# A change to a kernel

A Trainium2 kernel in raw Bass. Each change is traced through the code before it is run; then its result is given, and at the end why.

## The inputs

From the reference program:

~~~python
D_MODEL = 1024
BATCH = 1
SEQ = 1024
DEPTH = 2
GRID_W = 64
CTX_LEN = 256
N_EVEN = (DEPTH + 1) // 2
N_ODD = DEPTH // 2
RET_HEADS = 4
RET_DK = 128
RET_DV = 128
RET_CHUNK = 128
CONV_CH = D_MODEL // 2
CONV_WIDTH = 31
MLA_HEADS = 8
MLA_Q_LORA = D_MODEL // 2
MLA_KV_LORA = D_MODEL // 4
MLA_NOPE = 128
MLA_ROPE = 64
MLA_V = 128
MLA_QK = MLA_NOPE + MLA_ROPE
ATTN_BLOCK = 128
N_EXPERTS = 16
EC_CAPACITY_FACTOR = 2
EXPERT_FF = 1024
ROPE_BASE = 10000.0
EPS = 1e-6
A_QK = RET_HEADS * RET_DK
A_V = RET_HEADS * RET_DV
EVEN_SPLIT = (A_QK, 2 * A_QK, 2 * A_QK + A_V, 2 * A_QK + 2 * A_V, 2 * A_QK + 3 * A_V, 2 * A_QK + 3 * A_V + CONV_CH)
EVEN_IN = 2 * A_QK + 3 * A_V + 2 * CONV_CH
EVEN_MIX = A_V + CONV_CH
ODD_SPLIT = (MLA_Q_LORA, MLA_Q_LORA + MLA_KV_LORA)
ODD_IN = MLA_Q_LORA + MLA_KV_LORA + MLA_ROPE
ODD_MIX = MLA_HEADS * MLA_V
kernel_name = "hybrid_retention_conv_mla_ecmoe_dit"
~~~

The reference program's inputs, by name, type and shape:

~~~text
x: float32 [1, 1024, 1024]
c: float32 [1, 1024]
ctx: float32 [1, 256, 1024]
c_ctx: float32 [1024]
mod_w: float32 [2, 1024, 6144]
mod_b: float32 [2, 6144]
norm1_g: float32 [2, 1024]
norm2_g: float32 [2, 1024]
ev_w_in: float32 [1, 1024, 3584]
ret_decay_f: float32 [1, 4]
ret_decay_b: float32 [1, 4]
ret_gn_g: float32 [1, 512]
conv_w: float32 [1, 31, 512]
conv_b: float32 [1, 512]
conv_ln_g: float32 [1, 512]
conv_ln_b: float32 [1, 512]
ev_w_out: float32 [1, 1024, 1024]
od_w_in: float32 [1, 1024, 832]
mla_q_a_g: float32 [1, 512]
mla_kv_a_g: float32 [1, 256]
mla_w_uq: float32 [1, 512, 1536]
mla_w_ukv: float32 [1, 256, 2048]
mla_qk_g_q: float32 [1, 192]
mla_qk_g_k: float32 [1, 192]
od_w_out: float32 [1, 1024, 1024]
router_w: float32 [2, 1024, 16]
moe_w_gate: float32 [2, 16, 1024, 1024]
moe_w_up: float32 [2, 16, 1024, 1024]
moe_w_down: float32 [2, 16, 1024, 1024]
~~~

## The kernel

This version passes the check below. Parts that the changes do not touch are left out, as marked.

~~~python
from contextlib import ExitStack
import concourse.bass as bass
from concourse import mybir
F32 = mybir.dt.float32
F32R = mybir.dt.float32r
U32 = mybir.dt.uint32
ALU = mybir.AluOpType
ACT = mybir.ActivationFunctionType
AX = mybir.AxisListType
P = 128
D = 1024
KD = D // P
SEQ = 1024
CTX = 256
XT = SEQ // P
# ... lines 16 to 19 left out
BANK = 512
# ... lines 21 to 38 left out
ROPE = 64
QKD = NOPE + ROPE
QL = 512
KVL = 256
KEYT = NT
NE = 16
# ... lines 45 to 50 left out
PIECES = 6
HALVES = 2 * PIECES
# ... lines 53 to 56 left out
class Signals:
    def __init__(self, nc, stage):
        self.nc, self.stage, self.held = nc, stage, []
    def __call__(self, name):
        s = self.nc.alloc_semaphore(self.stage + "_" + name)
# ... lines 62 to 74 left out
        self.ring, self.at = ring, at
# ... lines 76 to 148 left out
        self.at = {(kind, n): i for i, (n, kind, _) in enumerate(self.pieces)}
# ... lines 150 to 164 left out
def front(nc, io, g, conv):
    with ExitStack() as st:
        tile = tiles_of(nc, st, "fr")
        sem = Signals(nc, "fr")
        f = Front()
        at = nc.sbuf_base
# ... lines 171 to 177 left out
        raw = [tile(f"raw{b}", [P, 4 * BANK]) for b in range(2)]
# ... lines 179 to 193 left out
        raw_in, x_in, cs_in = sem.pair("raw_in"), sem.pair("x_in"), sem.pair("cs_in")
# ... lines 195 to 202 left out
        hi_set, lo_set, half_free = sem("hi_set"), sem("lo_set"), sem("half_free")
# ... lines 204 to 221 left out
        with nc.Block() as block:
            @block.sync
            def _(sp):
# ... lines 225 to 236 left out
                def load_raw(i):
                    n, kind, _ = f.pieces[i]
                    if i >= 2:
                        last, last_kind, _ = f.pieces[i - 2]
                        if last_kind == "w":
                            sp.wait_ge(lo_set, last + 1)
# ... lines 243 to 248 left out
                    sp.dma_start(raw[i % 2][:, :], src).then_inc(raw_in[i % 2], 16)
# ... lines 250 to 325 left out
            def _(pe):
# ... lines 327 to 337 left out
                def products(s, b):
# ... lines 339 to 345 left out
                    elif t == 0:
                        pe.wait_ge(lo_set, m + 1)
# ... lines 348 to 359 left out
                    for i, (k, n) in enumerate(order):
                        if s == 0 and i == 8:
                            pe.wait_ge(lo_set, m + 1)
# ... lines 363 to 400 left out
                for s in range(f.STEPS):
# ... lines 402 to 406 left out
                    if 0 <= j < f.MODS:
                        i = f.at["mod", j]
                        pe.wait_ge(raw_in[i % 2], f.arrived("mod", j)[1])
# ... lines 410 to 413 left out
            def _(act):
# ... lines 415 to 421 left out
                def high_w(m):
                    b, n = f.arrived("w", m)
                    act.wait_ge(raw_in[b], n)
                    if m >= 3:
                        c, half = divmod(m - 3, 2)
                        if half:
                            act.wait_ge(prod, NT * (c + 1))
                        else:
                            act.wait_ge(half_free, c + 1)
                    nc.scalar.copy(whi[m % 3][:, :, :], slot(b)).then_inc(hi_set, 1)
                def high_h(t):
                    act.wait_ge(h_turned, t + 2)
                    nc.scalar.copy(hh[t][:, :, :], g.psum[:, 0:2, :].rearrange("p a (k n) -> p (a k) n", n=P)).then_inc(hh_set, 1)
                def evacuate(s):
# ... lines 436 to 453 left out
                    if c == 3:
                        nc.scalar.activation(dst, src, ACT.Copy, scale=HD ** -0.5).then_inc(evac, 1)
                    elif c < 5:
                        nc.scalar.copy(dst, src).then_inc(evac, 1)
                    else:
                        nc.scalar.activation(dst, src, ACT.Silu).then_inc(evac, 1)
                def copy_turned(s):
# ... lines 461 to 466 left out
                    else:
                        if s - 2 in QK:
                            act.wait_ge(turned_out[s % 2], stored(QK, s - 2))
                        nc.scalar.copy(turned_to[s % 2], g.psum[:, 5 + s % 2, :]).then_inc(turn_copied, 1)
# ... lines 471 to 474 left out
                nc.scalar.copy(gain, g.psum[:, 0:2, :].rearrange("p a n -> p (a n)")).then_inc(gain_set, 1)
                square(0)
                for n in range(2):
                    act.wait_ge(spread, 3 + 2 * n)
                    nc.scalar.copy(brow[0][:, n * BANK:(n + 1) * BANK], g.psum[:, 4 + n, :]).then_inc(b_set, 1)
# ... lines 480 to 498 left out
            def _(dve):
# ... lines 500 to 512 left out
                def first_low(n):
                    dve.wait_ge(hh_set, n + 1)
                    nc.vector.tensor_tensor(hl[0][:, 4 * n:4 * n + 4, :], g.psum[:, n, :].rearrange("p (k n) -> p k n", n=P),
                                            hh[0][:, 4 * n:4 * n + 4, :].bitcast(F32), ALU.subtract).then_inc(hl_set, 1)
# ... lines 517 to 519 left out
                def scale(t):
                    b, m = t % 2, int(t >= XT)
                    dve.wait_ge(rstd_set, 2 * t + 2)
                    if t == XT:
                        dve.wait_ge(a_made, 3)
                    if t == 1:
                        dve.wait_ge(spread, 1)
                    else:
                        dve.wait_ge(h_turned, t)
                    nc.vector.scalar_tensor_tensor(h[b], x[b], rstd[b][:, 0:1], arow[m], ALU.mult, ALU.mult).then_inc(scaled, 1)
                    dve.wait_ge(scaled, t + 2)
                    nc.vector.tensor_tensor(h[b], h[b], brow[m], ALU.add).then_inc(h_set, 1)
                def low_h(t):
                    dve.wait_ge(hh_set, t + 2)
                    nc.vector.tensor_tensor(hl[t][:, :, :], g.psum[:, 0:2, :].rearrange("p a (k n) -> p (a k) n", n=P),
                                            hh[t][:, :, :].bitcast(F32), ALU.subtract).then_inc(hl_set, 1)
                def low_w(m):
                    b, _ = f.arrived("w", m)
                    dve.wait_ge(hi_set, m + 1)
                    nc.vector.tensor_tensor(wlo[m % 3][:, :, :], slot(b), whi[m % 3][:, :, :].bitcast(F32),
                                            ALU.subtract).then_inc(lo_set, 1)
# ... lines 541 to 627 left out
def retention(nc, io, g, conv):
    with ExitStack() as st:
        tile = tiles_of(nc, st, "re")
        sem = Signals(nc, "re")
# ... lines 632 to 670 left out
        def hs(x, h, at=0):
            return x[:, at + h * HD:at + (h + 1) * HD]
        with nc.Block() as block:
# ... lines 674 to 774 left out
            def _(dve):
# ... lines 776 to 784 left out
                nc.vector.tensor_tensor(lg[:, :], lg[:, :], lga[:, :], ALU.subtract).then_inc(setup, 1)
# ... lines 786 to 913 left out
            def _(act):
# ... lines 915 to 928 left out
                nc.scalar.activation(decay[:, :], lg[:, :], ACT.Exp, scale=float(P)).then_inc(tables_made, 1)
                act.wait_ge(ln_in, 16)
                def cut(i):
# ... lines 932 to 934 left out
                    nc.scalar.copy(ys[:, :].rearrange("p (j n) -> p j n", j=4), conv.y[:, :, c0:c0 + P]).then_inc(c_cut, 1)
# ... lines 936 to 947 left out
                for i in range(NT):
# ... lines 949 to 953 left out
                    nc.scalar.activation(yn[:, :], g.psum[:, 6, :], ACT.Identity, bias=cnm[:, 0:1],
                                         scale=crs[:, 0:1]).then_inc(c_normed, 1)
# ... lines 956 to 968 left out
def mixer_out(nc, io, g, layer):
# ... lines 970 to 974 left out
    with ExitStack() as st:
        tile = tiles_of(nc, st, f"mo{layer}")
        sem = Signals(nc, f"mo{layer}")
# ... lines 978 to 997 left out
        wh_set, wl_set = sem("wh_set"), sem("wl_set")
# ... lines 999 to 1027 left out
        with nc.Block(no_gpsimd_drain=True) as block:
# ... lines 1029 to 1086 left out
            def _(pe):
# ... lines 1088 to 1097 left out
                def output(a, c, ks):
                    for k in ks:
                        if a.t == 0 and c == 0 and k % 2 == 0:
                            pe.wait_ge(wl_set, k // 2 + 1)
# ... lines 1102 to 1180 left out
                pe.wait_ge(wh_set, 1)
# ... lines 1182 to 1186 left out
            def _(dve):
                dve.sem_inc(split, 2)
                def low_w(n, c):
                    dve.wait_ge(wh_set, n + 1)
                    if even and n < 2:
                        for k in range(2 * n, 2 * n + 2):
                            last = nc.vector.scalar_tensor_tensor(wl[:, k, :], g.ring[:, k * D:(k + 1) * D], gn[:, k:k + 1],
                                                                  wh[:, k, :].bitcast(F32), ALU.mult, ALU.subtract)
                    else:
                        last = nc.vector.tensor_tensor(w_low[:, c], g.ring[:, c], w_high[:, c].bitcast(F32), ALU.subtract)
                    last.then_inc(wl_set, 1)
                def low(a):
                    dve.wait_ge(high_set, a.t + 1)
                    nc.vector.tensor_tensor(mix_low[a.b][:, :], mix[a.b], mix_high[a.b][:, :].bitcast(F32),
                                            ALU.subtract).then_inc(split, 1)
# ... lines 1202 to 1310 left out
            def _(act):
# ... lines 1312 to 1314 left out
                def high_w(n, c):
                    if even and n < 2:
                        for k in range(2 * n, 2 * n + 2):
                            last = nc.scalar.activation(wh[:, k, :], g.ring[:, k * D:(k + 1) * D], ACT.Copy,
                                                        scale=gn[:, k:k + 1])
                    else:
                        last = nc.scalar.copy(w_high[:, c], g.ring[:, c])
                    last.then_inc(wh_set, 1)
                def copy_r(a):
                    act.wait_ge(r_turned, a.t + 2)
                    act.wait_ge(split, a.t + 1)
                    nc.scalar.copy(mix[a.b][:, 0:HALF], g.psum[:, 0, :]).then_inc(mix_set, 1)
                def high(a):
# ... lines 1328 to 1331 left out
                    nc.scalar.copy(mix_high[a.b][:, :], mix[a.b]).then_inc(high_set, 1)
                turned_bank = g.psum[:, 5:7, :].rearrange("p a n -> p (a n)")
                def copy_b(s):
# ... lines 1335 to 1337 left out
                    nc.scalar.copy(aT, turned_bank).then_inc(bT_set, 1)
                def copy_a(p, n=None):
# ... lines 1340 to 1345 left out
                    nc.scalar.copy(aT[:, c], turned_bank[:, c]).then_inc(aT_set, 1)
                def copy_aff(q):
# ... lines 1348 to 1351 left out
                    nc.scalar.copy(g.affT[r, c0:c0 + P], g.psum[0:NE, 7, P:2 * P]).then_inc(affT_set, 1)
# ... lines 1353 to 1405 left out
def load_half(sp, io, g, expert, m):
# ... lines 1407 to 1409 left out
    sp.dma_start(g.ring[:, c0:c0 + w], rows(io["moe_w"], expert * PIECES + i)[:, b * w:(b + 1) * w]
                 ).then_inc(g.half_in[m], 16)
def load_later(sp, io, g, part):
    w = KD * (QL + KVL + ROPE)
    if part == 0:
        for j in range(4):
            c = slice(j * w // 4, (j + 1) * w // 4)
            sp.dma_start(g.ring[:, c], io["od_w_in"][:, c]).then_inc(g.later_in[j], 16)
        sp.dma_start(g.ring[:, w:w + D], io["norm1_g"][1].partition_broadcast(P)).then_inc(g.later_rows_in, 16)
    else:
        for m, which in enumerate((SC1, SH1)):
# ... lines 1421 to 1426 stand in the diff
        nr = self.nr = 32 * (3 - layer) - NE
        self.val, self.idx = tile("val", [nr, CAPX]), tile("idx", [nr, CAPX], U32)
# ... lines 1429 to 1437 left out
    def weights(self, sp):
        for m in range(HALVES):
            load_half(sp, self.io, self.g, self.layer * NE, m)
    def sort(self, dve):
        nc, g, ctx, val, idx, rank, both = self.nc, self.g, self.ctx, self.val, self.idx, self.rank, self.both
# ... lines 1443 to 1471 left out
        nc.vector.scalar_tensor_tensor(step[:, :], ia, float(-half), ib, ALU.add, ALU.subtract).then_inc(chosen, 1)
# ... lines 1473 to 1486 left out
    def turn(self, pe):
        nc, g = self.nc, self.g
        pe.wait_ge(self.rank_set, 6 if self.ctx else 4)
# ... lines 1490 to 1506 left out
def experts(nc, io, g, layer):
    ctx = layer == 0
    acc = io["x1_d"] if layer == 0 else io["out"]
    base = 16 * NE * layer
    with ExitStack() as st:
        tile = tiles_of(nc, st, f"ex{layer}")
        sem = Signals(nc, f"ex{layer}")
        whi = [tile(f"whi{n}", [P, 4, BANK], F32R) for n in range(RING)]
        wlo = [tile(f"wlo{n}", [P, 4, BANK], F32R) for n in range(RING)]
        carve = Carve(g.ring, PIECES * PIECE)
# ... lines 1517 to 1522 left out
        hi_set, lo_set, half = sem("hi_set"), sem("lo_set"), sem("half")
# ... lines 1524 to 1526 left out
        if ctx:
            xc, xcT = g.xc, tile("xcT", [P, KD, CAPC])
            silc, hc = tile("silc", [P, 2, P]), tile("hc", [P, 2, P])
# ... lines 1530 to 1535 stand in the diff
            return g.ring[:, i * PIECE:(i + 1) * PIECE].rearrange("p (k n) -> p k n", k=KD)
        def known(e):
            return isinstance(e, int)
        with nc.Block(no_gpsimd_drain=True) as block:
            @block.sync
            def _(sp):
                sp.dma_start(grow[:, :], mod_row(io["mod_d"], 0, layer, G2)).then_inc(row_in, 16)
                if ctx:
# ... lines 1544 to 1547 left out
                with sp.Fori(0, NE - 1) as e:
                    for m in range(HALVES):
                        sp.wait_ge(lo_set, HALVES * e + (m + 1))
                        if ctx:
                            settle(sp, g)
                            sp.wait_ge(c_read, 3 * e + (ORDER[m][0] // 2 + 1))
                        load_half(sp, io, g, e + (layer * NE + 1), m)
                if layer == 0:
                    sp.wait_ge(lo_set, HALVES * (NE - 1) + TAKEN[1])
                    settle(sp, g)
                    sp.wait_ge(c_read, 3 * (NE - 1) + 1)
                    settle(sp, g)
                    load_later(sp, io, g, 0)
                    sp.wait_ge(lo_set, HALVES * (NE - 1) + TAKEN[3])
                    settle(sp, g)
                    sp.wait_ge(c_read, 3 * (NE - 1) + 2)
# ... lines 1564 to 1566 left out
            def _(pool):
# ... lines 1568 to 1570 left out
                def add(dst, idx, e, src, done):
                    pool.indirect_dma_start(dst, bass.IndirectOffsetOnAxis(ap=idx[:, e:e + 1], axis=0), src[:, :], None,
                                            compute_op=ALU.add).then_inc(done, 16)
                def tokens(e):
                    pool.wait_ge(x_turned, e)
                    gather(xs, g.idx_x, e, g.xs_in)
# ... lines 1577 to 1594 stand in the diff
            @block.tensor
            def _(pe):
                def turn_x(e):
                    pe.wait_ge(g.xs_in, 16 * (e + 1) + base)
                    last = transpose_tile(nc, g, 4, xs)
                    if ctx:
                        pe.wait_ge(g.xc_in, 16 * (e + 1))
                        if not (known(e) and e < 2):
                            pe.wait_ge(yc_set, e - 1)
# ... lines 1604 to 1621 left out
                def context_up(e, j):
# ... lines 1623 to 1632 left out
                    last.then_inc(c_read, 1)
                def context_down(e):
# ... lines 1635 to 1641 left out
                    last.then_inc(c_read, 1)
                def products(e, m):
                    i, b = ORDER[m]
                    pe.wait_ge(lo_set, HALVES * e + m + 1)
# ... lines 1646 to 1658 left out
                    for k in range(4):
                        for first, (x, w) in enumerate(((hi, whi), (hi, wlo), (lo, whi))):
# ... lines 1661 to 1663 left out
                    last.then_inc(half, 1)
                def step(e, final=False):
                    for m in range(HALVES):
# ... lines 1667 to 1673 stand in the diff
                        if m == 7 and not final:
                            turn_x(e + 1)
                        if m == 8:
                            turn_h(e, 1)
                        if ctx and m == 9:
                            turn_c(e, final)
# ... lines 1680 to 1685 left out
                step(NE - 1, final=True)
            @block.scalar
            def _(act):
                def high(e, m):
                    i, b = ORDER[m % HALVES]
                    act.wait_ge(g.half_in[m % HALVES], 16 * (e + m // HALVES + 1) + base)
                    if m >= RING or not (known(e) and e == 0):
                        act.wait_ge(half, HALVES * e + m - RING + 1)
                    nc.scalar.copy(whi[m % RING][:, :, :], slot(i)[:, 4 * b:4 * b + 4, :]).then_inc(hi_set, 1)
                def silu(e, i):
                    act.wait_ge(half, HALVES * e + 2 * i + 2)
# ... lines 1697 to 1704 left out
                def copy_xc(e):
                    act.wait_ge(x_turned, e + 1)
                    nc.scalar.copy(xcT[:, :, :], g.psum[:, 7, 256:512].rearrange("p (k n) -> p k n", k=KD)).then_inc(xc_set, 1)
# ... lines 1708 to 1711 left out
                def silu_c(e):
                    act.wait_ge(c_read, 3 * e + 2)
# ... lines 1714 to 1717 left out
                def copy_hc(e):
                    act.wait_ge(c_turned, e + 1)
                    nc.scalar.copy(hcT[:, :, :], g.psum[:, 7, 256:512].rearrange("p (k n) -> p k n", k=2)).then_inc(c_hT, 1)
                def step(e, final=False):
# ... lines 1722 to 1734 left out
                    if ctx:
                        if not final:
                            copy_xc(e + 1)
                        copy_hc(e)
                    if not final:
                        for m in range(HALVES, HALVES + RING):
                            high(e, m)
                for m in range(RING):
                    high(0, m)
                high_x(0)
                if ctx:
                    copy_xc(0)
                step(0)
# ... lines 1748 to 1753 stand in the diff
                    i, b = ORDER[m % HALVES]
                    dve.wait_ge(hi_set, HALVES * e + m + 1)
                    n = m % RING
                    nc.vector.tensor_tensor(wlo[n][:, :, :], slot(i)[:, 4 * b:4 * b + 4, :], whi[n][:, :, :].bitcast(F32),
                                            ALU.subtract).then_inc(lo_set, 1)
# ... lines 1759 to 1764 left out
                def low_x(e):
                    for b in range(2):
                        dve.wait_ge(xh_set, 2 * e + b + 1)
                        c = slice(4 * b, 4 * b + 4)
                        nc.vector.tensor_tensor(xl[:, c, :], g.psum[:, 4 + b, :].rearrange("p (k n) -> p k n", k=4),
                                                xh[:, c, :].bitcast(F32), ALU.subtract).then_inc(x_set, 1)
                def low_h(e, q):
                    dve.wait_ge(hh_set, 2 * e + q + 1)
                    c = slice(4 * q, 4 * q + 4)
                    nc.vector.tensor_tensor(hl[:, c, :], g.psum[:, q, :].rearrange("p (k n) -> p k n", k=4),
                                            hh[:, c, :].bitcast(F32), ALU.subtract).then_inc(hl_set, 1)
# ... lines 1776 to 1781 left out
                def out(e, n):
                    dve.wait_ge(half, HALVES * e + 11 + n)
# ... lines 1784 to 1788 left out
                def out_c(e):
                    dve.wait_ge(c_read, 3 * e + 3)
                    if not (known(e) and e == 0):
                        dve.wait_ge(c_out, 16 * e)
                    nc.vector.scalar_tensor_tensor(yc[:, :], g.psum[:, 7, 0:256], g.gate_c[:, bass.ds(e, 1)], growc[:, :],
                                                   ALU.mult, ALU.mult).then_inc(yc_set, 1)
                def step(e, final=False):
                    for i in range(3):
                        low(e, 4 + 2 * i)
                        gated(e, i)
                        low(e, 5 + 2 * i)
                    low_h(e, 0)
                    low(e, 10)
                    gated(e, 3)
                    low(e, 11)
                    if ctx:
                        gated_c(e)
                    if not final:
                        low_x(e + 1)
                    low_h(e, 1)
                    if not final:
                        low(e, 12)
                        low(e, 13)
# ... lines 1812 to 1820 stand in the diff
                    low(0, m)
                low_x(0)
                for m in range(2, RING):
                    low(0, m)
                dve.wait_ge(row_in, 80 if ctx else 16)
                step(0)
# ... lines 1827 to 1832 stand in the diff
    OF_HEAD = XT + NT
    ORDER = [0, 1, 8, 2, 9, 3, 4, 5, 6, 7]
    AHEAD = 3
# ... lines 1836 to 1838 left out
    def __init__(self):
# ... lines 1840 to 1846 left out
        at = {step[:1] + step[2:]: s for s, step in enumerate(self.steps) if step[1] == 0}
# ... lines 1848 to 1856 left out
        for i in range(AH * XT // 2):
            a, at = 2 * i, 5 * i - self.AHEAD
# ... lines 1859 to 1874 left out
def latent_attention(nc, io, g):
    hd = Heads()
    down_w = QL + KVL + ROPE
    w_in_n = KD * down_w
    chunks = ((0, 512), (512, 1024), (1024, TOK))
    with ExitStack() as st:
        tile = tiles_of(nc, st, "la")
        sem = Signals(nc, "la")
        def ringed(name, shape, first):
            return nc.alloc_sbuf_tensor_at("la_" + name, shape, F32R, offset=g.ring_at + 4 * first)
        rows_at = g.later_rows
        up_at = rows_at + 4 * D + 2 * w_in_n
        sets = [0, rows_at + 4 * D]
        qh, ql, kh, kl = ([ringed(f"{n}{s}", shape, sets[s] + first) for s in range(2)]
                          for n, shape, first in (("qh", [P, 2, SEQ], 0), ("ql", [P, SEQ], 2 * SEQ),
                                                  ("kh", [P, 2, TOK], 3 * SEQ), ("kl", [P, 2, TOK], 3 * SEQ + 2 * TOK)))
        v_at = 3 * SEQ + 4 * TOK
        assert sets[0] + v_at + TOK <= rows_at
# ... lines 1893 to 1900 stand in the diff
        uq = [g.ring[:, up_at + 4 * QKD * b:up_at + 4 * QKD * (b + 1)].rearrange("p (k n) -> p k n", k=4) for b in range(2)]
        made_dump = g.ring[:, up_at + 8 * QKD:up_at + 9 * QKD]
        at = nc.sbuf_base
        arena = tile("arena", [P, 6 * D])
        assert nc.sbuf_base == at + 24 * D
        x = [arena[:, b * D:(b + 1) * D] for b in range(2)]
        hh, hl = ([nc.alloc_sbuf_tensor_at(f"la_{n}{b}", [P, KD, P], F32R, offset=at + 4 * D * (2 + 2 * m + b))
                   for b in range(2)] for m, n in enumerate(("hh", "hl")))
        prob = [arena[:, b * TOK:(b + 1) * TOK] for b in range(4)]
        prob += [g.ring[:, a:a + TOK] for a in (rows_at, rows_at + TOK, low_at[1] + TOK, low_at[1] + 2 * TOK)]
        assert rows_at + 2 * TOK <= low_at[0] and low_at[1] + 3 * TOK <= up_at
        oT = [arena[:, 4 * TOK + s * BANK:4 * TOK + (s + 1) * BANK] for s in range(2)]
        cq = tile("cq", [P, XT, QL])
# ... lines 1914 to 1916 left out
        at = nc.sbuf_base
# ... lines 1918 to 1921 left out
        pTh, pTl = ([nc.alloc_sbuf_tensor_at(f"la_{n}{b}", [P, BANK], F32R, offset=at + 4 * first)
                     for b, first in enumerate(firsts)]
                    for n, firsts in (("pTh", (0, BANK)), ("pTl", (D, D + QL + KVL))))
# ... lines 1925 to 1928 left out
        pe_in = [tile(f"pe_in{b}", [P, ROPE]) for b in range(2)]
        kpg, qpg, ta, tb = (tile(n, [P, ROPE]) for n in ("kpg", "qpg", "ta", "tb"))
# ... lines 1931 to 1934 left out
        ss, hm, hr = (g.ring[:, small_at + 4 * n:small_at + 4 * n + 3] for n in range(3))
        hrq = [g.ring[:, small_at + 12 + XT * s:small_at + 12 + XT * (s + 1)] for s in range(2)]
# ... lines 1937 to 1943 stand in the diff
        lat_sq, lat_root, cn_set, lat_turned, ch_set, c_set = (sem(n) for n in (
            "lat_sq", "lat_root", "cn_set", "lat_turned", "ch_set", "c_set"))
# ... lines 1946 to 1948 left out
        made, out_set, sq_set, chain, hi_set, lo_set = (sem(n) for n in (
            "made", "out_set", "sq_set", "chain", "hi_set", "lo_set"))
# ... lines 1951 to 1976 left out
        with nc.Block() as block:
            @block.sync
            def _(sp):
# ... lines 1980 to 2012 left out
                for h in range(AH):
# ... lines 2014 to 2020 left out
                    if h == AH - 1:
                        sp.wait_ge(scored, XT * (AH - 1))
                        settle(sp, g)
                        sp.dma_start(g.ring[:, 0:WOUT], io["od_w_out"]).then_inc(g.wout_in, 16)
# ... lines 2025 to 2033 left out
            def _(pe):
# ... lines 2035 to 2039 left out
                def down(p, bank, c0, width, free, done):
                    b = p % 2
                    if p:
                        pe.wait_ge(free, p if bank == 3 else xs_at[p])
# ... lines 2044 to 2052 stand in the diff
                    last.then_inc(done, 1)
                def turn_lat(p):
                    pe.wait_ge(cn_set, p + 1)
# ... lines 2056 to 2107 left out
                def sums(tile):
# ... lines 2109 to 2111 left out
                    if k == 0 and n:
                        pe.wait_ge(o_set, n)
                    for i, (w, p) in enumerate(((vh, pTh), (vl, pTh), (vh, pTl))):
# ... lines 2115 to 2121 stand in the diff
                for p in range(NT + 2):
                    queries, keys = hd.first[p]
                    latent = p < NT and order[p] < XT
                    if 1 <= p < NT - 1:
                        turn_h(p + 1)
                    if latent:
                        down(p, 2, 0, QL, latq_out, q_sum)
                    elif p < NT:
                        down(p, 3, QL, KVL + ROPE, latkv_out, kv_sum)
# ... lines 2131 to 2142 left out
                for slot in hd.SLOTS:
# ... lines 2144 to 2148 left out
                    for n, c in hd.pieces.get(slot, ()):
                        if c == 0:
                            if n % XT == 0:
                                pe.wait_ge(lo_set, hd.OF_HEAD * (n // XT + 1))
# ... lines 2153 to 2158 left out
                            last.then_inc(scored, 1)
                    tile = hd.tile(slot - 1)
                    if tile is not None:
# ... lines 2162 to 2170 stand in the diff
                        act.wait_ge(lat_sq, p - 2)
                    elif p:
                        act.wait_ge(squared, p)
                    nc.scalar.activation(dump, x[p % 2], ACT.Square, accum_out=ssq[p % 2][:, :]).then_inc(squared, 1)
                def high_h(p):
# ... lines 2176 to 2178 left out
                    nc.scalar.copy(hh[p % 2][:, :, :].rearrange("p k n -> p (k n)"),
                                   g.psum[:, 0:2, :].rearrange("p a n -> p (a n)")).then_inc(hh_set, 1)
                def latent_q(p):
# ... lines 2182 to 2186 left out
                    nc.scalar.copy(lat[:, 0:QL], g.psum[:, 2, :]).then_inc(latq_out, 1)
                def latent_kv(p):
# ... lines 2189 to 2199 left out
                    nc.scalar.copy(lat[:, QL:], g.psum[:, 3, 0:KVL]).then_inc(latkv_out, 1)
                def high_c(p):
# ... lines 2202 to 2205 left out
                    nc.scalar.copy(ckh[:, t, :], g.psum[:, 6, 0:KVL]).then_inc(ch_set, 1)
                def high_up(h):
# ... lines 2208 to 2210 left out
                    nc.scalar.copy(ukvh[:, :, :], ukv[:, :, :]).then_inc(kvh_set, 1)
                def place(s):
                    turn, make = hd.turn(s), hd.make(s)
                    act.wait_ge(out_set, s + 1)
                    if turn is not None:
# ... lines 2216 to 2219 left out
                        nc.scalar.copy(dst[:, :, cols(t)], turned_to(turn)).then_inc(hi_set, 1)
# ... lines 2221 to 2227 left out
                def high_p(tile):
# ... lines 2229 to 2231 left out
                    nc.scalar.copy(pTh[tile % 2][:, :], g.psum[:, turn_bank(tile), :]).then_inc(ph_set, 1)
                def exponents(m):
# ... lines 2234 to 2239 left out
                    nc.scalar.activation(prob[m % 8], scores(m), ACT.Exp, bias=nmax[:, 0:1],
                                         scale=hrq[m // XT % 2][:, m % XT:m % XT + 1],
                                         accum_out=esum[:, :]).then_inc(exp_set, 1)
                def normalise(m):
                    act.wait_ge(inv_set, m + 1)
                    nc.scalar.activation(prob[m % 8], prob[m % 8], ACT.Copy, scale=inv[:, 0:1]).then_inc(normed, 1)
                def out(n):
                    act.wait_ge(summed, KEYT * (n + 1))
# ... lines 2248 to 2262 stand in the diff
                    if 1 <= p < NT - 1:
                        high_h(p + 1)
                    if p + 2 < NT:
# ... lines 2266 to 2296 left out
                    if slot in hd.up:
                        high_up(hd.up[slot])
                out(hd.BATCHES - 1)
# ... lines 2300 to 2306 stand in the diff
                    b, s = p % 2, int(order[p] >= XT)
                    dve.wait_ge(x_in[b], 16 * (p // 2 + 1))
                    dve.wait_ge(rstd_set, 2 * p + 2)
                    nc.vector.scalar_tensor_tensor(x[b], x[b], rstd[b][:, 0:1], arow[s], ALU.mult, ALU.mult).then_inc(scaled, 1)
                    dve.wait_ge(scaled, p + 1)
                    nc.vector.tensor_tensor(x[b], x[b], brow[s], ALU.add).then_inc(h_set, 1)
                def low_h(p):
# ... lines 2314 to 2316 left out
                    nc.vector.tensor_tensor(hl[p % 2][:, :, :].rearrange("p k n -> p (k n)"),
                                            g.psum[:, 0:2, :].rearrange("p a n -> p (a n)"),
                                            hh[p % 2][:, :, :].rearrange("p k n -> p (k n)").bitcast(F32),
                                            ALU.subtract).then_inc(hl_set, 1)
# ... lines 2321 to 2328 left out
                def low_c(p):
                    t = order[p]
                    dve.wait_ge(ch_set, p + 1)
                    nc.vector.tensor_tensor(ckl[:, t, :], g.psum[:, 6, 0:KVL], ckh[:, t, :].bitcast(F32),
                                            ALU.subtract).then_inc(c_set, 1)
                def low_up(h):
                    dve.wait_ge(kvh_set, h + 1)
                    nc.vector.tensor_tensor(ukvl[:, :, :], ukv[:, :, :], ukvh[:, :, :].bitcast(F32), ALU.subtract).then_inc(kvl_set, 1)
                def take(s):
                    turn, make = hd.turn(s), hd.make(s)
                    dve.wait_ge(made, s + 1)
                    if s >= 3:
                        dve.wait_ge(hi_set, s - 2)
                        if hd.steps[s - 3][0] == "k":
                            dve.wait_ge(lo_set, s - 2)
                    c = slice(256 if make is None else first_col(make), 256 if turn is None else 512)
                    nc.vector.tensor_copy(taken[:, s % 3, c], g.psum[:, bank(s), c]).then_inc(out_set, 1)
                def low(s):
# ... lines 2347 to 2352 left out
                    if kind == "k":
                        nc.vector.tensor_tensor(vl[b][:, t, :], taken[:, turn % 3, P:2 * P], vh[b][:, t, :].bitcast(F32),
                                                ALU.subtract)
                        nc.vector.tensor_tensor(kl[b][:, :, cols(t)], turned_to(turn), kh[b][:, :, cols(t)].bitcast(F32),
                                                ALU.subtract).then_inc(lo_set, 1)
                    else:
                        nc.vector.tensor_tensor(ql[b][:, cols(t)], turned_to(turn)[:, 0, :],
                                                qh[b][:, 0, cols(t)].bitcast(F32), ALU.subtract)
                        nc.vector.tensor_tensor(qh[b][ROPE:P, 1, cols(t)], turned_to(turn)[ROPE:P, 1, :],
                                                qh[b][ROPE:P, 1, cols(t)].bitcast(F32),
                                                ALU.subtract).then_inc(lo_set, 1)
                def low_p(tile):
# ... lines 2365 to 2367 left out
                    nc.vector.tensor_tensor(pTl[tile % 2][:, :], g.psum[:, turn_bank(tile), :],
                                            pTh[tile % 2][:, :].bitcast(F32), ALU.subtract).then_inc(pl_set, 1)
# ... lines 2370 to 2377 left out
                def inverse(m):
                    dve.wait_ge(exp_set, m + 1)
                    if m:
                        dve.wait_ge(normed, m)
# ... lines 2382 to 2396 stand in the diff
                dve.wait_ge(gq_set, 1)
                nc.vector.tensor_tensor(gq[:, 0:NOPE], gq[:, 0:NOPE], gk[:, 0:NOPE], ALU.mult).then_inc(gq_set, 1)
                low_h(1)
                dve.wait_ge(a_made, 2)
                scale(2)
                for p in range(NT + 2):
# ... lines 2403 to 2406 left out
                    if 1 <= p < NT - 2:
                        scale(p + 2)
# ... lines 2409 to 2417 left out
                for s in hd.tail:
                    take(s)
                    low(s)
                for slot in hd.SLOTS:
# ... lines 2422 to 2428 left out
                    if slot in hd.beside:
                        take(hd.beside[slot])
                        low(hd.beside[slot])
                    if slot in hd.up:
# ... lines 2433 to 2442 stand in the diff
                    if p >= 2:
                        pool.wait_ge(scaled, p - 1)
# ... lines 2445 to 2448 left out
                def latent_root(p):
# ... lines 2450 to 2453 left out
                    nc.gpsimd.tensor_scalar(lms[:, 0:1], lss[:, 0:1], 1.0 / QL, EPS, ALU.mult, ALU.add).then_inc(lat_root, 1)
                    nc.gpsimd.tensor_scalar(lms[:, 1:2], lss[:, 1:2], 1.0 / KVL, EPS, ALU.mult, ALU.add).then_inc(lat_root, 1)
                    pool.wait_ge(lat_root, 3 * p + 2)
                    nc.gpsimd.tensor_tensor(lrs[:, :], lms[:, :], g.mhalf[:, 0:2], ALU.pow).then_inc(lat_root, 1)
                def rope(signal, n, out, src, t):
                    sn = cs[:, t, ROPE:2 * ROPE].rearrange("p (a s m) -> p a s m", a=2, s=2)
                    sv, tv = (y.rearrange("p (a s m) -> p a s m", a=2, s=2) for y in (src, tb[:, :]))
                    nc.gpsimd.tensor_tensor(ta[:, :], src, cs[:, t, 0:ROPE], ALU.mult).then_inc(signal, 1)
# ... lines 2462 to 2467 left out
                    else:
                        nc.gpsimd.tensor_tensor(out.rearrange("p (c n) -> p c n", c=2),
                                                ta[:, :].unsqueeze(1).to_broadcast([P, 2, ROPE]),
                                                tb[:, :].unsqueeze(1).to_broadcast([P, 2, ROPE]), ALU.add).then_inc(signal, 1)
# ... lines 2472 to 2480 left out
                def step(make):
# ... lines 2482 to 2489 left out
                    if kind == "k":
# ... lines 2491 to 2498 left out
                        nc.gpsimd.tensor_scalar(twice.rearrange("p (c n) -> p c n", c=2),
                                                kbase[:, t, :].unsqueeze(1).to_broadcast([P, 2, ROPE]), hr[:, b:b + 1], None,
                                                ALU.mult).then_inc(chain, 1)
                    else:
# ... lines 2503 to 2507 left out
                        nc.gpsimd.tensor_tensor(qpg[:, :], pe, gq[:, NOPE:], ALU.mult).then_inc(chain, 1)
                        pool.wait_ge(chain, n + 3)
# ... lines 2510 to 2517 stand in the diff
                pool.wait_ge(gq_set, 2)
                for p in range(NT + 2):
# ... lines 2520 to 2536 left out
class Shared:
    def __init__(self, nc, st):
# ... lines 2539 to 2545 left out
        self.ident_in, self.mhalf_set = nc.alloc_semaphore("ident_in"), nc.alloc_semaphore("mhalf_set")
        self.tick = nc.alloc_semaphore("tick")
        self.wout_in = nc.alloc_semaphore("wout_in")
# ... lines 2549 to 2554 stand in the diff
        tile = self.tile
        self.ring_at = self.nc.sbuf_base
        self.ring = tile("ring", [P, EVC * 2 * PW])
# ... lines 2558 to 2560 left out
        self.idx_s = tile("idx_s", [P, NE], U32)
# ... lines 2562 to 2583 left out
def lay_out(inputs, np):
# ... lines 2585 to 2597 left out
    def rope(dim, pad):
# ... lines 2599 to 2604 left out
        ctx = np.concatenate([np.ones((pad, dim)), np.zeros((pad, dim))], axis=1)
# ... lines 2606 to 2657 left out
~~~

## The check

Each version is built for the chip and then run in the instruction-level simulator with its race detector on. The run must end, and the outputs must be finite and agree with the reference within bounds. A version can fail by a data race, a semaphore race, a deadlock, NaN or inf, wrong values, a read of memory that it has not written, or a refusal by the build. The simulator fills memory that was never written with NaN and refuses most reads of bytes that still belong to an earlier tile.

## Change 1, to the kernel above

~~~diff
--- before.py
+++ after.py
@@ -1421,6 +1421,14 @@
             for s in range(2):
                 a = g.later_rows + (2 * s + m) * D
                 sp.dma_start(g.ring[:, a:a + D], mod_row(io["mod_d"], s, 1, which)).then_inc(g.later_rows_in, 16)
+def latent_weights(nc, g):
+    w = QL + KVL + ROPE
+    raw = g.ring[:, 0:KD * w].rearrange("p (k n) -> p k n", k=KD)
+    at = g.later_rows + 4 * D
+    high, low = (nc.alloc_sbuf_tensor_at("la_" + n, [P, KD, w], F32R, offset=g.ring_at + 4 * (at + m * KD * w))
+                 for m, n in enumerate(("wih", "wil")))
+    return raw, high, low
+APART = 6
 class Routing:
     def __init__(self, nc, io, g, layer, tile, sem):
         self.nc, self.io, self.g, self.layer, self.ctx = nc, io, g, layer, layer == 0
@@ -1530,6 +1538,7 @@
             hcT = tile("hcT", [P, 2, P])
             yc, growc = tile("yc", [P, 256]), tile("growc", [P, 256])
             xc_set = sem("xc_set")
+            raw_in, in_high, in_low = g.latent_weights = latent_weights(nc, g)
             c_read, c_sil, c_h, c_turned, c_hT, yc_set, c_out = (
                 sem("c_" + n) for n in ("read", "sil", "h", "turned", "hT", "y", "out"))
         def slot(i):
@@ -1577,18 +1586,22 @@
                     if ctx:
                         gather(xc, g.idx_c, e, g.xc_in)
                 segments = acc.rearrange("t (s c) -> (t s) c", c=256)
+                def add_context(e):
+                    pool.wait_ge(yc_set, e + 1)
+                    if e:
+                        pool.wait_ge(c_out, 16 * e)
+                    add(segments, g.idx_s, e, yc, c_out)
                 for e in range(NE):
                     if e + 1 < NE:
                         tokens(e + 1)
-                    if ctx:
-                        pool.wait_ge(yc_set, e + 1)
-                        if e:
-                            pool.wait_ge(c_out, 16 * e)
-                        add(segments, g.idx_s, e, yc, c_out)
+                    if ctx and e + 1 < NE:
+                        add_context(e)
                     pool.wait_ge(y_set, 2 * e + 2)
                     if e:
                         pool.wait_ge(acc_out, 16 * e)
                     add(acc, g.idx_x, e, ys, acc_out)
+                if ctx:
+                    add_context(NE - 1)
                 pool.wait_ge(acc_out, 16 * NE)
                 if ctx:
                     pool.wait_ge(c_out, 16 * NE)
@@ -1667,7 +1680,7 @@
                         products(e, m)
                         if ctx and m in (3, 7):
                             context_up(e, m // 4)
-                        if ctx and m == 10:
+                        if ctx and m == (11 if final else 10):
                             context_down(e)
                         if m == 4:
                             turn_h(e, 0)
@@ -1748,6 +1761,12 @@
                 with act.Fori(1, NE - 1) as e:
                     step(e)
                 step(NE - 1, final=True)
+                if ctx:
+                    act.wait_ge(c_read, 3 * NE)
+                    act.wait_ge(lo_set, HALVES * NE)
+                    for k in range(KD):
+                        act.wait_ge(g.later_in[k // 2], 16)
+                        nc.scalar.copy(in_high[:, k, :], raw_in[:, k, :]).then_inc(g.wih_set, 1)
             @block.vector
             def _(dve):
                 def low(e, m):
@@ -1812,9 +1831,11 @@
                     out(e, 0)
                     if not final:
                         low(e, 14)
-                    if ctx:
+                    if ctx and not final:
                         out_c(e)
                     out(e, 1)
+                    if ctx and final:
+                        out_c(e)
                     if not final:
                         low(e, 15)
                 for m in range(2):
@@ -1827,6 +1848,11 @@
                 with dve.Fori(1, NE - 1) as e:
                     step(e)
                 step(NE - 1, final=True)
+                if ctx:
+                    for k in range(APART):
+                        dve.wait_ge(g.wih_set, k + 1)
+                        nc.vector.tensor_tensor(in_low[:, k, :], raw_in[:, k, :], in_high[:, k, :].bitcast(F32),
+                                                ALU.subtract).then_inc(g.wil_set, 1)
         sem.release()
 class Heads:
     LAG = 2
@@ -1893,8 +1919,7 @@
         vh = [ringed(f"vh{s}", [P, KEYT, P], a + v_at) for s, a in enumerate(sets)]
         low_at = [rows_at + 4 * D - TOK, sets[1] + v_at + TOK]
         vl = [ringed(f"vl{s}", [P, KEYT, P], a) for s, a in enumerate(low_at)]
-        wih, wil = (ringed(n, [P, KD, down_w], rows_at + 4 * D + m * w_in_n) for m, n in enumerate(("wih", "wil")))
-        raw_w = g.ring[:, 0:w_in_n].rearrange("p (k n) -> p k n", k=KD)
+        raw_w, wih, wil = g.latent_weights
         gain = g.ring[:, w_in_n:w_in_n + D]
         arow, brow = ([g.ring[:, rows_at + (2 * s + m) * D:rows_at + (2 * s + m + 1) * D] for s in range(2)]
                       for m in range(2))
@@ -1937,7 +1962,7 @@
         nraw, nmax, esum, inv = (g.ring[:, small_at + 28 + n:small_at + 29 + n] for n in range(4))
         x_in = sem.pair("x_in")
         a_made, small_in, gq_set, cs_in = (sem(n) for n in ("a_made", "small_in", "gq_set", "cs_in"))
-        wh_set, wl_set, wlp_set = sem("wh_set"), sem("wl_set"), sem("wlp_set")
+        wl_set = sem("wl_set")
         squared, rstd_set, scaled, h_set = sem("squared"), sem("rstd_set"), sem("scaled"), sem("h_set")
         h_turned, hh_set, hl_set = sem("h_turned"), sem("hh_set"), sem("hl_set")
         q_sum, kv_sum, latq_out, latkv_out = sem("q_sum"), sem("kv_sum"), sem("latq_out"), sem("latkv_out")
@@ -2044,9 +2069,10 @@
                     pe.wait_ge(hl_set, p + 1)
                     for k in range(KD):
                         if p == 0:
-                            pe.wait_ge(wl_set, min(k, 4) + 1)
-                            if k > 4:
-                                pe.wait_ge(wlp_set, k - 4)
+                            if k < APART:
+                                pe.wait_ge(g.wil_set, k + 1)
+                            else:
+                                pe.wait_ge(wl_set, k - APART + 1)
                         for n, (a, w) in enumerate(((hh, wih), (hh, wil), (hl, wih))):
                             last = nc.tensor.matmul(g.psum[:, bank, 0:width], a[b][:, k, :], w[:, k, c0:c0 + width],
                                                     start=(k == 0 and n == 0), stop=(k == KD - 1 and n == 2))
@@ -2115,7 +2141,6 @@
                         last = nc.tensor.matmul(g.psum[:, 7, :], w[s][:, k, :], p[b][:, :],
                                                 start=(k == 0 and i == 0), stop=(k == KEYT - 1 and i == 2))
                     last.then_inc(summed, 1)
-                pe.wait_ge(wh_set, 1)
                 turn_idle(nc, g, 7, 36)
                 turn_h(0)
                 turn_idle(nc, g, 7, 12)
@@ -2162,9 +2187,6 @@
                         sums(tile)
             @block.scalar
             def _(act):
-                def high_w(k):
-                    act.wait_ge(g.later_in[k // 2], 16)
-                    nc.scalar.copy(wih[:, k, :], raw_w[:, k, :]).then_inc(wh_set, 1)
                 def square(p):
                     act.wait_ge(x_in[p % 2], 16 * (p // 2 + 1))
                     if p > 2:
@@ -2248,15 +2270,9 @@
                     if n >= 2:
                         act.wait_ge(o_out[n % 2], 16 * (n // 2))
                     nc.scalar.copy(oT[n % 2], g.psum[:, 7, :]).then_inc(o_set, 1)
-                for k in range(2):
-                    high_w(k)
                 square(0)
                 square(1)
-                for k in range(2, 5):
-                    high_w(k)
                 high_h(0)
-                for k in range(5, KD):
-                    high_w(k)
                 for p in range(NT + 2):
                     queries, keys = hd.first[p]
                     latent = p < NT and order[p] < XT
@@ -2300,7 +2316,7 @@
             @block.vector
             def _(dve):
                 def low_w(k):
-                    dve.wait_ge(wh_set, k + 1)
+                    dve.wait_ge(g.wih_set, k + 1)
                     nc.vector.tensor_tensor(wil[:, k, :], raw_w[:, k, :], wih[:, k, :].bitcast(F32),
                                             ALU.subtract).then_inc(wl_set, 1)
                 def scale(p):
@@ -2382,15 +2398,12 @@
                     nc.vector.reciprocal(inv[:, :], esum[:, :]).then_inc(inv_set, 1)
                 dve.wait_ge(g.later_rows_in, 80)
                 nc.vector.scalar_tensor_tensor(arow[0], arow[0], 1.0, gain, ALU.add, ALU.mult).then_inc(a_made, 1)
-                low_w(0)
-                low_w(1)
+                for k in range(APART, KD):
+                    low_w(k)
                 dve.wait_ge(a_made, 1)
                 scale(0)
-                low_w(2)
+                scale(1)
                 low_h(0)
-                low_w(3)
-                low_w(4)
-                scale(1)
                 nc.vector.scalar_tensor_tensor(arow[1], arow[1], 1.0, gain, ALU.add, ALU.mult).then_inc(a_made, 1)
                 dve.wait_ge(small_in, 64)
                 nc.vector.tensor_scalar(gq[:, :], gq[:, :], QKD ** -0.5, None, ALU.mult).then_inc(gq_set, 1)
@@ -2433,10 +2446,6 @@
                         low_up(hd.up[slot])
             @block.gpsimd
             def _(pool):
-                def low_w(k):
-                    pool.wait_ge(wh_set, k + 1)
-                    nc.gpsimd.tensor_tensor(wil[:, k, :], raw_w[:, k, :], wih[:, k, :].bitcast(F32),
-                                            ALU.subtract).then_inc(wlp_set, 1)
                 def root(p):
                     b = p % 2
                     pool.wait_ge(squared, p + 1)
@@ -2510,8 +2519,6 @@
                         rope(chain, n + 3, twice, qpg[:, :], t)
                 root(0)
                 root(1)
-                for k in range(5, KD):
-                    low_w(k)
                 root(2)
                 pool.wait_ge(small_in, 64)
                 pool.wait_ge(cs_in, 16)
@@ -2549,6 +2556,7 @@
         self.wout_count = [48, 80]
         self.later_in = [nc.alloc_semaphore(f"later_in{j}") for j in range(4)]
         self.later_rows, self.later_rows_in = 3 * SEQ + 5 * TOK, nc.alloc_semaphore("later_rows_in")
+        self.wih_set, self.wil_set = nc.alloc_semaphore("wih_set"), nc.alloc_semaphore("wil_set")
         self.xs_in, self.xc_in = nc.alloc_semaphore("xs_in"), nc.alloc_semaphore("xc_in")
         self.half_in = [nc.alloc_semaphore(f"half_in{j}") for j in range(HALVES)]
     def after_front(self):
~~~

### Trace

1. The diff in order.
- `latent_weights` returns raw `g.ring[:, 0:KD*w]` and F32R aliases `la_wih`, `la_wil`; `APART = 6`.
- `experts`, layer 0, sets `g.latent_weights`.
- Pool: `add_context`; the last context add moves behind the last `acc` add.
- PE: the final `context_down` moves from m=10 to m=11.
- Act, after the final step: waits on `c_read`, `lo_set`, `later_in`, then eight copies into `in_high`, incrementing `g.wih_set`.
- DVE: the final `out_c` moves behind `out(e, 1)`; then six subtracts into `in_low`, incrementing `g.wil_set`.
- `latent_attention`: takes the aliases; drops `wh_set` and `wlp_set`; `down` waits change; `high_w` and Pool's `low_w` go; DVE runs `low_w(6)`, `low_w(7)` and an earlier `scale(1)`.
- `Shared`: two new semaphores.

2. Addresses, in fp32 words of the ring. w = 512+256+64 = 832, so KD*w = 6656. NT = 10 tiles give TOK = 1280, so `later_rows` = 3072+6400 = 9472. Raw is 0..6656, gain 6656..7680, rows 9472..13568, `in_high` 13568..20224, `in_low` 20224..26880. In `experts`, `slot(i)` has KD=8 rows of 512, so PIECE = 4096 and the six pieces end at 24576. `carve` starts there. `in_high` therefore lies over pieces 3 and 4; `in_low` lies over 4, 5 and the carve. These are the ranges the old `ringed` formula gave, under the same names, each now allocated once.

3. Does Act overwrite pieces still being read? Readers of a slot are Act's `high`, DVE's `low`, and PE's context products. `act.wait_ge(lo_set, HALVES * NE)` asks for 192. DVE issues lows 0..3 before the steps, then 4..15 in each non-final step and 4..11 in the last: 4 + 15*12 + 8 = 192. So every low has finished, and each low waited for its high. `act.wait_ge(c_read, 3 * NE)` asks for 48: two `context_up` and one `context_down` for each of 16 experts. All three kinds of reader are closed by these two waits.

4. Is the raw there? `load_later` part 0 cuts 6656 words in four, 1664 each, or two k rows. Act waits `g.later_in[k // 2]` at 16 for each k. SP's part 0 needs `c_read` 46 and a low count, neither of which needs Act's new copies, so there is no cycle. Part 1 writes rows 9472..13568, disjoint from `in_high` at 13568.

5. DVE's `in_low`. Row k spans 20224+832k; k=4 ends at 24384 and k=5 covers 24384..25216. Rows 0..4 lie in pieces 4 and 5, already freed through `wih_set`. Row 5 enters the carve by 640 words. Can a carved tile there still be in use? The carve list is left out. `wih_set` follows `c_read` 48, and the final `context_down` now comes after `products(e, 11)`. The Trainium skill's TensorE page says matmuls start and complete in program order, so count 48 means every PE read of the expert operands has ended, including the transposes of a gathered tile. PE-fed uses are covered. One kind of reader not covered is the accumulating DMA out of `ys` or `yc`. `yc` is a separate `tile("yc", ...)`. Whether `ys` begins within those 640 words is not printed. The stop at six rows, leaving rows 6 and 7 (25216..26880) to the next stage, fits a 1024-word tile such as `xs` first. On printed lines no conflict is shown.

6. Pool. For e=0..14 the context add runs as before. At e=15 Pool waits `y_set` 32, waits `acc_out` 240, adds `ys`, then waits `yc_set` 16 and `c_out` 240. DVE's final order is `out(15,0)`, `out(15,1)`, `out_c(15)`; `out_c` waits `c_out` 240, from the add of expert 14, already issued. No cycle: `y_set` 32 comes before `yc_set` 16 on DVE, and Pool asks in that order. The closing `pool.wait_ge(c_out, 16 * NE)` still follows the last add. Could the two adds collide in DRAM? The context add and the token add of one expert were already unordered before. The move additionally takes away the wait for context add 14's own count, `c_out` 240, ahead of token add 15. They reach rows through `idx_s` and `idx_x`; the segment index table's contents are left out, but layer 0 draws context tokens and sequence tokens from separate gathers, so the row sets are disjoint.

7. PE's final move. `context_down(15)` needs `c_hT` from Act's `copy_hc`, which stands in Act's final step, before the new waits. DVE's `out(15,1)` waits `half` 12*15+12 = 192, met by `products(15, 11)`, which no longer follows `context_down`. Then `out_c` waits `c_read` 48. Bank 7's columns are read by `out_c` alone after that increment. In a middle trip, e=7, m stays 10 and `out_c` keeps its place.

8. Layer 1: `ctx` is false, so none of the new names is read there. `latent_attention` reads `g.latent_weights`, which `experts` of layer 0 filled.

9. `down` at p=0: k=0..5 wait `wil_set` 1..6; k=6,7 wait `wl_set` 1,2. DVE's `low_w(6)` waits `g.wih_set` 7 and increments `wl_set` to 1; `low_w(7)` makes 2. `in_high` is implied, since each low waited for its high. Later p need nothing more, all eight k having been awaited. Each semaphore has one incrementing engine.

10. DVE's new order: `arow[0]`, lows 6 and 7, `scale(0)`, `scale(1)`, `low_h(0)`. Does `scale(1)` wait on something behind `low_h(0)`? It needs `x_in[1]` 16 and `rstd_set` 4. Those come from Act's `square(1)`, before `high_h(0)`, and Pool's `root(1)`, which no longer stands ahead of any low. `arow[1]` was also made after `scale(1)` before, so the tile uses `arow[0]`. `scaled` is awaited at 1, then 2. Pool's `root(2)` waits `scaled` 1, met by `scale(0)`.

11. The removed `pe.wait_ge(wh_set, 1)` only held back `turn_idle`, whose result nothing printed reads. The removed Act and Pool code carried `later_in` and `wh_set`; DVE's raw reads for rows 6 and 7 are now ordered through `wih_set`. Overwrites of the raw range by queries come after PE's `down`, which waited for all subtracts. Operands: Act copy SBUF to SBUF, DVE subtract with both inputs at partition 0, legal.

12. Forecast: the riskiest access is the `in_low` row 5 write into the carve at 24576..25216. `act.wait_ge(c_read, 3 * NE)` behind the moved `context_down`, carried to DVE by `wih_set`, closes it for PE's reads. No other place leaves a count unmet. A pass is expected; a race at the carve is the residual.

Verdict before the run: it passes the check (chance of passing: 83 in 100).

### Result

The version passed the check. It also gave the right result on a Trainium2 chip.

## Why change 1 passed

A near version read memory that it had not written, or went out of bounds:

~~~text
RuntimeError: Attempt to read data for sbuf tensor la_wih_9585 (id: 156) accessed memory that's potentially conflicting with
  - ex_wih_7592 (line 1428, 
~~~

From that version to this one:

~~~diff
--- before.py
+++ after.py
@@ -1422,9 +1422,9 @@
                 a = g.later_rows + (2 * s + m) * D
                 sp.dma_start(g.ring[:, a:a + D], mod_row(io["mod_d"], s, 1, which)).then_inc(g.later_rows_in, 16)
-def latent_weights(nc, g, prefix):
+def latent_weights(nc, g):
     w = QL + KVL + ROPE
     raw = g.ring[:, 0:KD * w].rearrange("p (k n) -> p k n", k=KD)
     at = g.later_rows + 4 * D
-    high, low = (nc.alloc_sbuf_tensor_at(prefix + n, [P, KD, w], F32R, offset=g.ring_at + 4 * (at + m * KD * w))
+    high, low = (nc.alloc_sbuf_tensor_at("la_" + n, [P, KD, w], F32R, offset=g.ring_at + 4 * (at + m * KD * w))
                  for m, n in enumerate(("wih", "wil")))
     return raw, high, low
@@ -1539,5 +1539,5 @@
             yc, growc = tile("yc", [P, 256]), tile("growc", [P, 256])
             xc_set = sem("xc_set")
-            raw_in, in_high, in_low = latent_weights(nc, g, "ex_")
+            raw_in, in_high, in_low = g.latent_weights = latent_weights(nc, g)
             c_read, c_sil, c_h, c_turned, c_hT, yc_set, c_out = (
                 sem("c_" + n) for n in ("read", "sil", "h", "turned", "hT", "y", "out"))
@@ -1920,5 +1920,5 @@
         low_at = [rows_at + 4 * D - TOK, sets[1] + v_at + TOK]
         vl = [ringed(f"vl{s}", [P, KEYT, P], a) for s, a in enumerate(low_at)]
-        raw_w, wih, wil = latent_weights(nc, g, "la_")
+        raw_w, wih, wil = g.latent_weights
         gain = g.ring[:, w_in_n:w_in_n + D]
         arow, brow = ([g.ring[:, rows_at + (2 * s + m) * D:rows_at + (2 * s + m + 1) * D] for s in range(2)]
~~~

The place most open to breaking is the move of the weight split from one stage to the next: `experts` writes the high weights and six of the eight low rows, and `latent_attention` reads them. The line `raw_in, in_high, in_low = g.latent_weights = latent_weights(nc, g)` makes one pair of tensors, and `raw_w, wih, wil = g.latent_weights` reads through those same handles. So `nc.scalar.copy(in_high[:, k, :], ...)` and the later reads of `wih` name one tensor, `la_wih`.

The near version called `latent_weights` twice, with "ex_" and "la_". Offset and shape were equal, so two tensors lay over the same bytes; the writes went to `ex_wih` and the reads to `la_wih`. The simulator stopped at a read of `la_wih_9585`, because those bytes belonged to `ex_wih_7592`. The deciding rule comes from the message and from the check's description: most reads through one allocated tensor are refused where the bytes still belong to another. The reading instruction is not named; it is likely a matmul or `low_w` of the new stage.

Order is kept apart from names: Act waits `c_read` at 3 * NE and `lo_set` at HALVES * NE before it overwrites ring pieces, and `wih_set` and `wil_set` carry the result on. The near version on a chip: not run. Its addresses were the same, so the refusal likely concerns the checker only.

The trace in hindsight. The forecast was right. Step 2 ("under the same names, each now allocated once") and step 8 hold the deciding fact, but without the rule on ownership of bytes; the last step put the risk at the carve instead.

Step 11 is false in "only held back `turn_idle`": the removed `pe.wait_ge(wh_set, 1)` stood ahead of `turn_h(0)` and the rest of PE's queue too. Step 10 is false in "Those come from Act's `square(1)`" as regards `x_in[1]`: `square(1)` waits for that semaphore and increments `squared`. The order it draws still holds. The counts 192, 48, 46, 240 and 640 recount correctly.

Step 5's tile order in the carve and step 6's "so the row sets are disjoint" rested on left-out lines. The pass shows no race reported at either place.

To carry over. When a buffer's writes move into an earlier stage while its reads stay in a later one, check that both go through one allocated tensor; most reads through one tensor of bytes written through another are refused by this simulator even where the addresses agree.
